# A change to a kernel

A Trainium2 kernel in raw Bass. Each change is traced through the code before it is run; then its result is given, and at the end why.

## The inputs

From the reference program:

~~~python
D_MODEL = 1024
BATCH = 1
SEQ = 256
DEPTH = 2
N_CONV_LAYERS = DEPTH // 2
N_ATTN_LAYERS = DEPTH - N_CONV_LAYERS
CONV_WIDTH = 3
HEAD_DIM = 64
N_HEADS = D_MODEL // HEAD_DIM
BRANCHES = ((128, 1), (512, 4), (2048, 16))
N_BRANCHES = len(BRANCHES)
Q_WIDTH = N_BRANCHES * N_HEADS * HEAD_DIM
D_FF = -(-8 * D_MODEL // (3 * 256)) * 256
ROPE_THETA = 10000.0
RMS_EPS = 1e-6
NEG_INF = -1e30
DEPTH_2 = 1
ATTN_HEADS = 8
HEAD_DIM_2 = D_MODEL // 16
ATTN_WIDTH = ATTN_HEADS * HEAD_DIM_2
ROPE_DIM = HEAD_DIM_2 // 4
ROPE_THETA_2 = 500000.0
MOBA_BLOCK = 256
MOBA_TOP_K = 3
QUERY_CHUNK = 64
POOL_WINDOWS = (2, 4, 8, 16)
POOL_GROUPS = len(POOL_WINDOWS)
POOL_WIDTH = D_MODEL // 2
POOL_GROUP_DIM = POOL_WIDTH // POOL_GROUPS
N_BRANCHES_2 = 2
IN_WIDTH = 3 * ATTN_WIDTH + POOL_WIDTH + N_BRANCHES_2 * D_MODEL
D_FF_2 = 2816
EPS = 1e-6
NEG_INF_2 = -1e30
_drawn_inputs = setup_inputs
def setup_inputs(seed=0):
    out = dict(first_inputs(seed))
    for name, value in second_inputs(seed + 1).items():
        if name != "x":
            out[name + "_2"] = value
    return out
def setup_inputs(seed=0):
    import zlib
    import numpy as np
    out = dict(_drawn_inputs(seed))
    spreads = {}
    factors = {'norm_mix_g_2': 8.0,
     'b_gate_2': 6.418,
     'q_norm_g_2': 8.0,
     'k_norm_g_2': 8.0,
     'pool_scale_2': 2.897,
     'norm_ffn_g_2': 7.173,
     'conv_b_2': 7.83}
    for name, (base, spread) in spreads.items():
        noise = np.random.default_rng([zlib.crc32(name.encode()), seed]).standard_normal(out[name].shape)
        drawn = base * np.exp(spread * noise) if base else spread * noise
        out[name] = __import__('jax').numpy.asarray(drawn.astype(out[name].dtype))
    for name, factor in factors.items():
        out[name] = (out[name] * factor).astype(out[name].dtype)
    return out
~~~

## The kernel

This version passes the check below. Parts that the changes do not touch are left out, as marked.

~~~python
from contextlib import ExitStack
import numpy as np
import concourse.bass as bass
from concourse import mybir
F32 = mybir.dt.float32
F32R = mybir.dt.float32r
BF16 = mybir.dt.bfloat16
I32 = mybir.dt.int32
ALU = mybir.AluOpType
ACT = mybir.ActivationFunctionType
AX = mybir.AxisListType
ds = bass.ds
P = 128
D = 1024
T = 256
KD = D // P
DFF = 2816
KF = DFF // P
HD = 64
QW = 3 * D
# ... lines 21 to 51 left out
    def n(self, j, i):
        return i * 4 + (self.n0 + j)
    def n2(self, j, i):
        return i * 8 + 2 * (self.n0 + j)
def build(nc, a, out):
# ... lines 57 to 59 left out
    with ctx:
# ... lines 61 to 63 left out
        def at(name, shape, dt, offset=None):
            size = int(np.prod(shape[1:])) * (2 if dt == BF16 else 4)
            if offset is None:
                offset = top[0]
                top[0] += (size + 31) // 32 * 32
                assert top[0] <= base + free - 64, (name, top[0] - base - free)
            names[name] = (offset, size)
            return nc.alloc_sbuf_tensor_at(name, shape, dt, offset=offset)
        def sem(name):
            return ctx.enter_context(nc.semaphore(name))
        SLOT = 3072
        raw = at("raw", [P, 4, SLOT // 2], F32)
        w_hi = at("w_hi", [P, 4, SLOT], F32R)
# ... lines 77 to 84 stand in the diff
        a_hi = at("a_hi", [P, KF, T], F32R)
# ... lines 86 to 90 left out
        g_qk = at("g_qk", [P, 2, HD], F32, m_at + 768)
        rope2 = at("rope2", [P, 2, 32], F32, m_at + 1280)
# ... lines 93 to 100 stand in the diff
        sq = at("sq", [P, 2, T], F32)
        small = at("small", [P, 80], F32)
        yg = at("yg", [P, 2, D], F32, y_at)
# ... lines 104 to 129 stand in the diff
        s_win = [at("s2", [P, 4, T + 16], F32, a_at + 4352), at("s4", [P, 3, T + 16], F32, a_at + 8704),
                 at("s8", [P, 2, T + 16], F32, a_at + 11968), at("s16", [P, 1, T + 16], F32, a_at + 14144)]
        b = a_at + 16384
# ... lines 133 to 149 left out
        ps = ctx.enter_context(nc.psum_tensor("ps", [P, 8, 512], F32))
        flat = ps[:].rearrange("p b c -> p (b c)")
# ... lines 152 to 170 left out
        def plain(w, c0=0):
            return lambda j, i: [(0, KD, 0, 256, w[:, :, ds(i * 1024 + (c0 + j * 256), 256)])]
        def attn_pieces(j, i):
            src, c0 = ((w_q, 0), (w_kv, 0), (w_kv, QW))[j]
# ... lines 175 to 199 left out
        by_name = {}
        chunk_at, landed, per_slot = [], [], [0] * 6
        for ph in phases:
# ... lines 203 to 216 left out
        product_done = sem("product_done")
        emptied = [sem(f"emptied{s}") for s in range(4)]
        x_in, x_rest_in, gain_in, ident_in = sem("x_in"), sem("x_rest_in"), sem("gain_in"), sem("ident_in")
        const_in, hybrid_in, out_stored = sem("const_in"), sem("hybrid_in"), sem("out_stored")
# ... lines 221 to 229 left out
        h_squared, h_rooted, col_set = sem("h_squared"), sem("h_rooted"), sem("col_set")
# ... lines 231 to 240 left out
        mid_ready = sem("mid_ready")
# ... lines 242 to 252 stand in the diff
        max_set = sem("max_set")
# ... lines 254 to 258 left out
        o_stored = sem("o_stored")
# ... lines 260 to 266 left out
        def slot(t, s, ph, j=0):
            return t[:, s, 0:ph.size(j)].rearrange("p (k c) -> p k c", k=ph.kts[j])
        def flat2(t):
            return t.rearrange("p k t -> p (k t)")
        class Chain:
# ... lines 272 to 277 left out
            def enter(self, i, per, first=0):
                self.i, self.per, self.start = i, per, self.count
                self.count -= first * per
                self.first = first
# ... lines 282 to 303 left out
        after = {"conv_out": 1, "down0": 2, "w_o": 3, "down1": 4, "w_out2": 5, "down2": 6}
# ... lines 305 to 308 left out
                  5: ((3, 0), (7, 4)), 6: ((4, 6), (5, 7))}
# ... lines 310 to 317 stand in the diff
        def wait_y(eng, bi, t, half):
# ... lines 319 to 327 left out
        def tok(t):
            return slice(t * P, (t + 1) * P)
# ... lines 330 to 333 left out
        rcol = small[:, 50:52]
        rparity = small[:, 42:44]
        def by_parity(t):
            return t.rearrange("p (b c) -> p c b", c=2)
        def by_token(t):
            return t[:].unsqueeze(1).to_broadcast([P, 2, T])
# ... lines 340 to 343 left out
        def run(eng, ph, body, chain=None, per=0, peel=0):
# ... lines 345 to 359 left out
        def wait_emptied(eng, ph, j, i, back=0):
# ... lines 361 to 384 left out
        def ahead(ph, j, i, split, by):
# ... lines 386 to 389 left out
                    split(p2, l2 % 4, l2 // 4)
# ... lines 391 to 400 stand in the diff
        def load_vectors(eng, g, signal):
            at_row = 0
            for name, n in VECS[g]:
# ... lines 404 to 410 left out
                eng.dma_start(vec_rows[at_row:at_row + n, g, :], src).then_inc(signal, 16)
                at_row += n
        @block.sync
        def _(sp):
            def load(ph, j, i):
                n = ph.n(j, i)
                late = (ph.empty_last and (not isinstance(i, int) or i > 0)) or (ph.name == "w_o" and j < 2)
                for part in range(2):
                    if ph.empty_last and j == 2 and not late:
                        sp.wait_ge(product_done, n - 2)
                    elif late:
                        sp.wait_ge(lo_ready, ph.n2(j, i) + (part - 7))
                    elif not isinstance(i, int) or n >= 2:
                        sp.wait_ge(lo_ready, ph.n2(j, i) + (part - 3))
                    r, flat_raw = raw_slot(ph, j, part)
                    dst = flat_raw.rearrange("p (k c) -> p k c", c=ph.cols)
                    for k0, kn, c0, cw, src in ph.part_pieces(j, i, part):
                        sp.dma_start(dst[:, k0:k0 + kn, c0:c0 + cw], src).then_inc(raw_in[r], 16)
            for half, landed_in in ((0, x_in), (1, x_rest_in)):
                c = half_cols(half)
                for t in range(2):
                    sp.dma_start(h[:, t, c], a["x"][0, t * P:(t + 1) * P, c]).then_inc(landed_in, 16)
            load(phases[0], 0, 0)
            load(phases[0], 1, 0)
            for g in range(1, len(VECS)):
# ... lines 436 to 448 stand in the diff
                l = c // KD
                sp.dma_start(g_post[:], a[name][l:l + 1, :].broadcast_to([P, D])).then_inc(post_in, 16)
            for ph in phases:
                if ph.name in ("down0", "down1"):
                    load_post(after[ph.name])
                if ph.name == "up1":
                    load_post(3)
                    sp.wait_ge(max_set, HEADS)
                    for dst, src in ((mask1, "c_mask1"), (rope2, "c_rope2"), (rcount, "c_rcount")):
                        sp.dma_start(dst[:], a[src]).then_inc(hybrid_in, 16)
                    for w, src in enumerate(("q_norm_g_2", "k_norm_g_2")):
                        sp.dma_start(g_qk[:, w, :], a[src].broadcast_to([P, HD])).then_inc(hybrid_in, 16)
# ... lines 461 to 479 left out
        def _(pe):
            def ready(ph, j, i, bank=True):
                pe.wait_ge(lo_ready, ph.n2(j, i) + 2)
                n = ph.n0 + j + (4 * i if isinstance(i, int) else 0)
                if bank and (used[n] > 0 or not isinstance(i, int)):
                    pe.wait_ge(emptied[n % 4], used[n] if isinstance(i, int) else i + used[n])
            def feature_major(ph, j, hi, lo, bank=None, kt=None, k0=0, signal=True, tile=None, middle=None):
                s = (ph.n0 + j) % 4
                bank = s if bank is None else bank
                wh, wl = slot(w_hi, s, ph), slot(w_lo, s, ph)
# ... lines 490 to 503 left out
            def feature_major_first(ph, j, hi, lo, bi):
                s = (ph.n0 + j) % 4
                wh, wl = slot(w_hi, s, ph), slot(w_lo, s, ph)
                outs = [(slice(m * P, (m + 1) * P), ps[:, s, m * T:(m + 1) * T]) for m in range(2)]
                for part in range(2):
                    k0, k1 = ph.part(j, part)
                    pe.wait_ge(hi_ready, ph.n2(j, 0) + part + 1)
                    for k in range(k0, k1):
                        pe.wait_ge(norm_hi, norm_count(bi, 0, 0, k))
                        for m, (c, o) in enumerate(outs):
                            nc.tensor.matmul(o, wh[:, k, c], hi[:, k, :], start=(k == 0 and m == 0), stop=False,
                                             skip_group_check=True)
# ... lines 516 to 574 left out
            def tokens_lo_weights(ph, j, t, ks, bank, hi, k0=0):
                wl, o = slot(w_lo, (ph.n0 + j) % 4, ph, j % 4), ps[:, bank, 0:ph.cols]
                pe.wait_ge(lo_ready, ph.n2(j, 0) + 2)
                for k in ks:
                    ins = nc.tensor.matmul(o, hi[:, k0 + k, tok(t)], wl[:, k, :], start=False, stop=(k == ks[-1]),
                                           skip_group_check=True)
                return ins
            def tokens_low(ph, j, t, ks, bank, lo, bi, k0=0):
                s = (ph.n0 + j) % 4
                wh = slot(w_hi, s, ph, j % 4)
                o = ps[:, bank, 0:ph.cols]
                for k in ks:
                    pe.wait_ge(norm_split, norm_count(bi, t, 0, k0 + k))
                    ins = nc.tensor.matmul(o, lo[:, k0 + k, tok(t)], wh[:, k, :], start=False, stop=(k0 + k == KD - 1),
                                           skip_group_check=True)
                return ins
# ... lines 591 to 597 left out
            def turn_x_pairs(bi, half):
                pe.wait_ge(h_set, h_count(bi, 1, half))
                for k in range(4):
                    for t in range(2):
                        c, c0 = half * 512 + k * P, k % 2 * T + t * P
# ... lines 603 to 605 left out
            def row(bi):
                pe.wait_ge(consts_set, 1)
                pe.wait_ge(diag_set, ROW_INDEX[bi] + 1)
                for t in range(2):
                    ins = nc.tensor.matmul(ps[:, ROW_BANK[bi], t * P:(t + 1) * P], ones[:], diag[bi][:, t, :], start=True,
                                           stop=True, skip_group_check=True)
                ins.then_inc(row_done, 1)
            def turn_pair(ph, u, p, guard=True):
# ... lines 614 to 616 left out
                for m in range(2):
                    for t in range(2):
                        c0 = m * T + t * P
                        ins = nc.tensor.transpose(ps[:, 4 + p, c0:c0 + P], mid_t[:, p, t, m * P:(m + 1) * P], ident[:])
                ins.then_inc(act_turned, 1)
            def token_major(ph, j, t, bank, hi, lo, signal=0, tile=None, done=product_done, parity=False):
                s = (ph.n0 + j) % 4
                wh, wl = slot(w_hi, s, ph), slot(w_lo, s, ph)
                o = ps[:, bank, 0:384]
                for k in range(KD):
                    if tile:
                        tile(k)
                    if parity:
                        high, low = by_parity(hi[:, k, :])[:, t, :], by_parity(lo[:, k, :])[:, t, :]
                    else:
                        high, low = hi[:, k, tok(t)], lo[:, k, tok(t)]
                    nc.tensor.matmul(o, high, wh[:, k, :], start=(k == 0), stop=False)
                    nc.tensor.matmul(o, high, wl[:, k, :], start=False, stop=False)
                    ins = nc.tensor.matmul(o, low, wh[:, k, :], start=False, stop=(k == KD - 1))
                if signal:
                    ins.then_inc(done, signal)
# ... lines 638 to 654 left out
            def turn_probs(src, at_, n):
                for kt in range(2):
                    for g in range(n):
                        for qt in range(kt, 2):
                            s0 = g * P if qt == 0 else n * P + g * 256 + kt * P
                            d0 = at_ + (g * 256 + qt * P if kt == 0 else n * 256 + g * P)
                            ins = nc.tensor.transpose(flat[:, d0:d0 + P], src[:, s0:s0 + P], ident[:])
                ins.then_inc(prob_turned, 1)
            def turn_parity():
# ... lines 664 to 693 stand in the diff
                            for block in range(4):
                                s0, d0 = hh * 1024 + qt * 512 + block * P, S_AT + hh * 1024 + block * T + qt * P
                                ins = nc.tensor.transpose(flat[:, d0:d0 + P], prob[:, s0:s0 + P], ident[:])
                    ins.then_inc(prob_turned, 1)
# ... lines 698 to 705 stand in the diff
                                f = slice(hh * HD, (hh + 1) * HD)
                                p0 = hh * 1024 + ((kt * T) if g == 0 else (g + 1) * T + kt * P)
                                o0 = O_AT if g == 0 else O_AT + kt * P
                                w = T if g == 0 else P
                                ins = nc.tensor.matmul(flat[f, o0:o0 + w], v_tok[:, kt, g * P + hh * HD:g * P + (hh + 1) * HD],
# ... lines 711 to 722 stand in the diff
                if first:
                    ready(ph, 0, i, bank=False)
                    tokens_high(ph, 0, 0, range(KD), banks[0], m_hi, 2)
# ... lines 726 to 751 stand in the diff
# ... lines 752 to 754 left out
# ... lines 755 to 790 stand in the diff
                                                  ident[:])
                ins.then_inc(qk_turned, 1)
# ... lines 793 to 1047 left out
        def _(act):
# ... lines 1049 to 1204 left out
                                         scale=QSCALE, accum_out=small[:, at_[2] + t:at_[2] + t + 1]).then_inc(exped, 1)
# ... lines 1206 to 1212 stand in the diff
                        softmax_exp(prob[:, c:c + 1024], (slice(0, 512), slice(512, 1024)), q * 2 + hh, SOFT2[hh])
# ... lines 1214 to 1225 stand in the diff
                    else:
                        split(ph, j, i + 1)
                def store_y():
                    act.wait_ge(head_done, q)
                    nc.scalar.activation(by_parity(y[:, ds(q - 1, 1), :].rearrange("p o t -> p (o t)")),
                                         flat[:, O_AT:O_AT + T].rearrange("p (c b) -> p c b", c=2), ACT.Copy)\
                        .then_inc(o_stored, 1)
                if tail:
# ... lines 1234 to 1236 left out
                    act.wait_ge(o_stored, 7)
                    nc.scalar.activation(m_hi[:, 6, :], y[:, 6, :], ACT.Copy).then_inc(o_hi, 1)
# ... lines 1239 to 1243 left out
                    nc.scalar.activation(by_parity(m_hi[:, 7, :]), flat[:, O_AT:O_AT + T].rearrange("p (c b) -> p c b", c=2),
# ... lines 1245 to 1270 stand in the diff
                    act.wait_ge(product_done, qk_chunk(k) + 1)
                    if k > 0:
                        act.wait_ge(qk_summed, k)
                    if k == 0:
                        act.wait_ge(col_set, 2 * 4 + 2)
# ... lines 1276 to 1279 left out
                elif what == "root":
                    act.wait_ge(qk_summed, k + 1)
                    nc.scalar.activation(small[:, 16:24], small[:, 8:16], ACT.Sqrt, bias=small[:, 0:1],
                                         scale=1.0 / HD).then_inc(qk_rooted, 1)
# ... lines 1284 to 1440 left out
        def _(dve):
            link = Chain(dve, v_seq)
# ... lines 1443 to 1464 left out
            def gain_y(bi, t, half):
# ... lines 1466 to 1470 left out
                if half == 0:
                    nc.vector.tensor_scalar(small[:, 68 + t:69 + t], small[:, 64 + t:65 + t], 1.0 / D, EPS, ALU.mult,
                                            ALU.add).then_inc(bias_set, 1)
            def residual(bi, t):
                dve.wait_ge(y_rooted, 2 * (bi - 1) + t + 1)
                link(nc.vector.reciprocal(small[:, 72 + t:73 + t], small[:, 70 + t:71 + t]))
                for half in range(2):
                    c = half_cols(half)
                    nc.vector.scalar_tensor_tensor(out=h[:, t, c], in0=yg[:, t, c], scalar=small[:, 72 + t:73 + t],
                                                   in1=h[:, t, c], op0=ALU.mult, op1=ALU.add).then_inc(h_set, 1)
            def invert(bi, t):
                dve.wait_ge(h_rooted, 2 * bi + t + 1)
                nc.vector.reciprocal(rcol[:, t:t + 1], small[:, 48 + t:49 + t]).then_inc(col_set, 1)
            def norm_lows(bi, t):
                for r in range(len(bounds[bi][1])):
                    for half in range(2):
# ... lines 1487 to 1497 stand in the diff
                    ins = nc.vector.tensor_scalar(diag[bi][:, t, :], ident[:], rcol[:, t:t + 1], None, ALU.mult)
                ins.then_inc(diag_set, 1)
            def set_row(bi):
                dve.wait_ge(row_done, ROW_INDEX[bi] + 1)
                link(nc.vector.tensor_copy(rstd[:], ps[:, ROW_BANK[bi], 0:T]))
            def boundary(bi, prev):
# ... lines 1504 to 1515 left out
                split(*next_chunk(prev, n + 1))
# ... lines 1517 to 1525 stand in the diff
            n_vec = sum(n for g in VECS for _, n in g)
# ... lines 1527 to 1536 left out
            set_diag(0)
# ... lines 1538 to 1546 stand in the diff
                    link(nc.vector.scalar_tensor_tensor(out=ang[:], in0=turns[:], scalar=-part, in1=ang[:],
                                                        op0=ALU.mult, op1=ALU.add))
# ... lines 1549 to 1552 left out
                nc.vector.tensor_scalar(ang[:], ang[:], PI_SAFE, -PI_SAFE, ALU.min, ALU.max).then_inc(angle_set, 1)
# ... lines 1554 to 1618 left out
            def normalise(src, spans, c, at_):
                dve.wait_ge(exped, c * 2 + 2)
                link(nc.vector.reciprocal(small[:, at_[3]:at_[3] + 2], small[:, at_[2]:at_[2] + 2]))
                for t, cols in enumerate(spans):
# ... lines 1623 to 1651 stand in the diff
                               q * 2 + hh, SOFT2[hh])
# ... lines 1653 to 1655 left out
                def split_next(j):
                    if last:
                        split(*next_chunk(ph, ph.count + j))
                    else:
# ... lines 1660 to 1671 stand in the diff
                    split(w_o_, 2, 0, parts=(0,))
# ... lines 1673 to 1682 left out
                    nc.vector.tensor_tensor(by_parity(m_lo[:, 7, :]), flat[:, O_AT:O_AT + T].rearrange("p (c b) -> p c b", c=2),
# ... lines 1684 to 1715 stand in the diff
                nc.vector.tensor_tensor(flat2(m_lo[:, k0:k1, :]), flat2(y[:, k0:k1, :]), flat2(m_hi[:, k0:k1, :]),
                                        ALU.subtract).then_inc(o_split, k1 - k0)
            def hybrid_qkv(r):
# ... lines 1719 to 1724 left out
                if r > 0:
                    dve.wait_ge(qk_turned, TURNS + r)
# ... lines 1727 to 1742 left out
                def table(c0, n):
                    return rope2[:, :, c0:c0 + n].unsqueeze(2).to_broadcast([P, 2, 4, n])
# ... lines 1745 to 1777 left out
            def emit(ph):
# ... lines 1779 to 1840 left out
                elif name == "qkv":
# ... lines 1842 to 1848 stand in the diff
# ... lines 1849 to 2010 left out
def constants():
# ... lines 2012 to 2015 left out
    by_parity = np.arange(T).reshape(T // 2, 2).T.reshape(T)
    parts = [np.where((k <= q) & (q - k <= w) & ((q - k) % d == 0), 0.0, NEG).astype(np.float32)[by_parity][:, by_parity]
             for w, d in BRANCHES]
    mask3 = np.concatenate([p[c, 0:T] if g == 0 else p[c, c] for c in (slice(0, P), slice(P, T))
                            for g, p in enumerate(parts)], axis=1)
# ... lines 2021 to 2027 stand in the diff
    c, s = np.cos(ang), np.sin(ang)
    rope2 = np.concatenate([c, c, -s, s], axis=1).astype(np.float32).reshape(2, P, 4 * r).transpose(1, 0, 2).copy()
# ... lines 2030 to 2053 left out
~~~

## The check

Each version is built for the chip and then run in the instruction-level simulator with its race detector on. The run must end, and the outputs must be finite and agree with the reference within bounds. A version can fail by a data race, a semaphore race, a deadlock, NaN or inf, wrong values, a read of memory that it has not written, or a refusal by the build. The simulator fills memory that was never written with NaN and refuses most reads of bytes that still belong to an earlier tile. The race detector takes semaphore waits and drains, with what follows from them, as order. Queue order serves between TensorE's matmuls and transposes, except in the row-tile case below; on another engine it does not order a compute instruction's write after an earlier compute instruction's read, whatever the distance. It also counts as data races, when nothing orders them, two engines on one PSUM bank and 32-partition quadrant, reads included; two matmuls from different row tiles of one tiling mode into one bank and quadrant; and two Pool instructions in which different Q7 cores both read or both write the same 16 partitions, the cores being counted from each operand's start partition. A wait on an engine's compute instruction covers its earlier compute instructions. Most reads of SBUF or PSUM bytes last written under another tensor's name are refused, padding included.

## Change 1, to the kernel above

~~~diff
--- before.py
+++ after.py
@@ -77,8 +77,8 @@
         raw_v = at("raw_v", [P, 2, SLOT // 2], F32, names["w_hi"][0] + SLOT * 4)
         w_lo = at("w_lo", [P, 4, SLOT], F32R)
         h = at("h", [P, 2, D], F32)
-        x_hi = at("x_hi", [P, KD, T], F32R)
-        x_lo = at("x_lo", [P, KD, T], F32R)
+        x_both = at("x_both", [P, 2, KD * T], F32R)
+        x_hi, x_lo = (x_both[:, w, :].rearrange("p (k t) -> p k t", k=KD) for w in range(2))
         y_at = top[0]
         y = at("y", [P, KD, T], F32)
         a_at = top[0]
@@ -93,8 +93,8 @@
         rcount = at("rcount", [P, 4, 16], F32, m_at + 1536)
         ident = at("ident", [P, P], F32)
         ones = at("ones", [P, P], F32)
-        cos = at("cos", [P, 2, HD], F32)
-        sin = at("sin", [P, 2, HD], F32)
+        cos = at("cos", [P, T], F32)
+        sin = at("sin", [P, T], F32)
         vec = at("vec", [P, 308], F32)
         rstd = at("rstd", [P, T], F32)
         acc = at("acc", [P, 2, T], F32)
@@ -104,26 +104,28 @@
         g_post = at("g_post", [P, D], F32, names["acc"][0])
         mid_t = at("mid_t", [P, 2, 2, T], F32, y_at)
         diag = {bi: at(f"diag{bi}", [P, 2, P], F32, y_at + o) for bi, o in ((0, 7168), (4, 4096), (5, 7168))}
+        diag[2] = at("diag2", [P, 2, P], F32, a_at + 30720 + 6144)
         mid = at("mid", [P, 2, 2, T], F32, y_at)
         gate = at("gate", [P, 2, 2, T], F32, y_at + 4096)
         up = at("up", [P, 2, T + 2], F32, a_at + 8192)
         cv = at("cv", [P, 2, T], F32, a_at + 8192 + 2080)
         vec_rows = at("vec_rows", [P, 4, P], F32, a_at + 8192)
-        pos_i = at("pos_i", [P, 2], I32, a_at + 14336)
-        pos_f = at("pos_f", [P, 2], F32, a_at + 14368)
-        invf = at("invf", [P, HD], F32, a_at + 14400)
-        ang = at("ang", [P, 2, HD], F32, a_at + 14656)
-        turns = at("turns", [P, 2, HD], F32, a_at + 15168)
-        wrap = at("wrap", [P, 2, HD], F32, a_at + 15680)
+        invf = at("invf", [P, 1], F32, a_at + 14304)
+        pos_i = at("pos_i", [P, T], I32, a_at + 14336)
+        pos_f = at("pos_f", [P, T], F32, a_at + 15360)
+        ang = at("ang", [P, T], F32, a_at + 16384)
+        turns = at("turns", [P, T], F32, a_at + 17408)
+        wrap = at("wrap", [P, T], F32, a_at + 18432)
         e = a_at
-        m_hi = at("m_hi", [P, KD, T], F32R, e)
-        kT = at("kT", [P, 3, T], F32, e + 8192)
-        qT = at("qT", [P, 3, T], F32, e + 11264)
+        m_both = at("m_both", [P, 2, 5632], F32R, e)
+        m_hi, m_lo = (m_both[:, w, 0:KD * T].rearrange("p (k t) -> p k t", k=KD) for w in range(2))
+        qkT = at("qkT", [P, 6, T], F32, e + 8192)
         v_tok = at("v_tok", [P, 2, 3 * P], F32, e + 14336)
-        rope_a = at("rope_a", [P, 2, 3 * P], F32, e + 17408)
-        m_lo = at("m_lo", [P, KD, T], F32R, e + 22528)
         prob = at("prob", [P, 2048], F32, e + 30720)
-        rope_b = at("rope_b", [P, 3 * P], F32, names["acc"][0])
+        qk_raw = at("qk_raw", [P, 4, 3 * P], F32, e + 30720)
+        rot_s = at("rot_s", [P, 3, 2, T], F32, names["w_lo"][0] + SLOT * 4)
+        rot_x = at("rot_x", [P, 2, T], F32, names["w_lo"][0] + SLOT * 4 + 6144)
+        rot_t = at("rot_t", [P, 2, T], F32, names["w_lo"][0] + SLOT * 4 + 8192)
         assert e + 39936 <= a_end
         gates = at("gates", [P, 16, T], F32, a_at)
         u_pad = at("u_pad", [P, 4, T + 16], F32, a_at)
@@ -242,11 +244,14 @@
         mid_hi = sem("mid_hi")
         mid_split = sem("mid_split")
         zeroed = sem("zeroed")
-        tile_a_done = sem("tile_a_done")
+        tile_done = sem("tile_done")
+        raw_copied = sem("raw_copied")
+        qk_summed_up = sem("qk_summed_up")
+        qk_swapped = sem("qk_swapped")
+        low_copied = sem("low_copied")
         parity_turned = sem("parity_turned")
         roped = sem("roped")
         qk_turned = sem("qk_turned")
-        qk_stored = sem("qk_stored")
         va_stored = sem("va_stored")
         v_stored = sem("v_stored")
         scored = sem("scored")
@@ -310,8 +315,8 @@
         SQUARE_BANK = {1: (2, 1), 2: (0, 1), 3: (4, 6), 4: (0, 1)}
         TURN_BANK = {1: ((2, 3), (4, 6)), 2: ((4, 5), (6, 7)), 3: ((4, 5), (6, 7)), 4: ((4, 5), (6, 7))}
         PAIR_TURN = {5: ((1, 5), (2, 6))}
-        ROW_BANK = {0: 6, 4: 7, 5: 7}
-        ROW_INDEX = {0: 0, 4: 1, 5: 2}
+        ROW_BANK = {0: 6, 2: 7, 4: 7, 5: 7}
+        ROW_INDEX = {0: 0, 2: 1, 4: 2, 5: 3}
         pair0 = {"up0": 0, "up1": 11}
         def y_count(bi, t, half):
             return 4 * (bi - 1) + Y_ORDER[bi].index((t, half)) + 1
@@ -391,10 +396,10 @@
             else:
                 split(ph, (j + by) % 4, i + (j + by) // 4)
         N_CONST = 16 * (sum(len(g) for g in VECS[1:]) + 3)
-        TILE_BANK, TILE_BANK_0 = (0, 1, 2, 0, 1, 2), (0, 1, 2, 3, 4, 5)
+        TILE_BANK_0, V_BANK = (0, 1, 2, 3, 4, 5), (0, 1)
         S_AT = 3 * 512
         O_AT = 7 * 512 + 256
-        TURNS = 4 * 8
+        ROPES, TURNS = 3 * 8, 2
         HEADS, PAIRS = 16, 8
         PAIR_S, PAIR_O = (4, 6), 5
         SOFT2 = ((2, 4, 6, 10), (32, 34, 36, 38))
@@ -436,13 +441,12 @@
                 load_vectors(sp, g, const_in)
             for dst, src in ((mask3, "c_mask3"), (invf, "c_invf")):
                 sp.dma_start(dst[:], a[src]).then_inc(const_in, 16)
-            with nc.allow_non_contiguous_dma(reason="256 positions"):
-                sp.dma_start(pos_i[:], a["positions"].rearrange("o (t p) -> p (o t)", p=P)).then_inc(const_in, 16)
+            sp.dma_start(pos_i[:], a["positions"].broadcast_to([P, T])).then_inc(const_in, 16)
             def load_post(bi):
                 if bi == 1:
                     sp.wait_ge(up_set, 4)
                 elif bi == 3:
-                    sp.wait_ge(roped, TURNS)
+                    sp.wait_ge(roped, ROPES)
                 else:
                     sp.wait_ge(yg_set, 4 * (bi - 1))
                 name, c = bounds[bi][0]
@@ -664,30 +668,43 @@
                 pe.wait_ge(col_set, 2 * 2 + 2)
                 for t in range(2):
                     for c in range(2):
-                        ins = nc.tensor.matmul(ps[t * HD:t * HD + HD, 7, c:c + 1], by_parity(ident[:])[:, c, :], rcol[:, t:t + 1],
+                        ins = nc.tensor.matmul(ps[t * HD:t * HD + HD, 7, T + c:T + c + 1], by_parity(ident[:])[:, c, :], rcol[:, t:t + 1],
                                                start=True, stop=True, skip_group_check=True)
                 ins.then_inc(parity_turned, 1)
+            def feature_tile(ph, j, g, bank, both):
+                s = (ph.n0 + j) % 4
+                wh, wl = slot(w_hi, s, ph), slot(w_lo, s, ph)
+                c, o = tok(g), ps[:, bank, :].rearrange("p (w t) -> p w t", w=2)
+                for k in range(KD):
+                    x = both[:, :, k * T:(k + 1) * T]
+                    nc.tensor.matmul(o, wh[:, k, c], x, start=(k == 0), stop=False, skip_group_check=True)
+                    ins = nc.tensor.matmul(o[:, 0, :], wl[:, k, c], x[:, 0, :], start=False, stop=(k == KD - 1),
+                                           skip_group_check=True)
+                return ins
             def attn_step(i, project, attend):
                 ph, q = by_name["qkv"], i - 1
                 first = isinstance(i, int) and i == 0
                 tail = isinstance(i, int) and i == 8
-                banks = TILE_BANK_0 if first else TILE_BANK
+                second = isinstance(i, int) and i == 1
+                banks = TILE_BANK_0
                 def score():
                     if isinstance(i, int) and i == 1:
                         pe.wait_ge(v_stored, 1)
-                    pe.wait_ge(qk_stored, q * 4 + 4)
+                    pe.wait_ge(roped, q * 3 + 3)
                     for qt in range(2):
                         for g in range(3):
                             k = slice(0, T) if g == 0 else tok(qt)
                             for hh in range(2):
                                 f = slice(hh * HD, (hh + 1) * HD)
                                 o0 = S_AT + hh * 1024 + qt * 512 + (0, 256, 384)[g]
-                                ins = nc.tensor.matmul(flat[:, o0:o0 + k.stop - k.start], qT[f, g, tok(qt)], kT[f, g, k],
+                                ins = nc.tensor.matmul(flat[:, o0:o0 + k.stop - k.start], qkT[f, g, tok(qt)], qkT[f, 3 + g, k],
                                                        start=True, stop=True, skip_group_check=True)
                                 if (qt, g) == (1, 2):
                                     ins.then_inc(scored, 1)
                 def turn_p():
                     pe.wait_ge(max_set, q * 2 + 2)
+                    if not (isinstance(i, int) and i == 1):
+                        pe.wait_ge(o_stored, q)
                     for hh in range(2):
                         pe.wait_ge(prob_set, q * 2 + (hh + 1))
                         for qt in range(2):
@@ -698,8 +715,6 @@
                 def value(q):
                     pe.wait_ge(prob_stored, q + 1)
                     pe.wait_ge(v_stored, q + 1)
-                    if not (isinstance(q, int) and q == 0):
-                        pe.wait_ge(o_stored, q)
                     for g in range(3):
                         for kt in range(2):
                             for hh in range(2):
@@ -711,12 +726,35 @@
                                                        prob[:, p0:p0 + w], start=(g == 0 and kt == 0), stop=(g == 2),
                                                        skip_group_check=True)
                     ins.then_inc(head_done, 1)
-                def turn(n):
-                    pe.wait_ge(roped, i * 4 + (n + 1))
-                    for g in range(3):
-                        ins = nc.tensor.transpose(ps[:, banks[n], g * P:(g + 1) * P], rope_a[:, n % 2, g * P:(g + 1) * P],
-                                                  ident[:])
+                def turn_raw(w):
+                    pe.wait_ge(raw_copied, 3 + w)
+                    for t in range(2):
+                        for g in range(3):
+                            c = (w * 3 + g) * T + t * P
+                            ins = nc.tensor.transpose(flat[:, c:c + P], qk_raw[:, 2 * w + t, g * P:(g + 1) * P], ident[:])
                     ins.then_inc(qk_turned, 1)
+                def project_tile(m):
+                    j, g, bank = m // 3, m % 3, m % 3
+                    if g == 0:
+                        ready(ph, j, i, bank=False)
+                    if m >= 3:
+                        pe.wait_ge(qk_summed_up, i * 6 + (m - 2))
+                    elif second:
+                        pe.wait_ge(qk_summed_up, 2 * m + 2)
+                    elif m == 2:
+                        pe.wait_ge(qk_summed_up, i * 6)
+                    else:
+                        pe.wait_ge(v_stored if m else va_stored, i)
+                    ins = feature_tile(ph, j, g, bank, x_both if j else m_both)
+                    ins.then_inc(product_done if g == 2 else tile_done, 1)
+                def value_tile(t):
+                    if t == 0:
+                        ready(ph, 2, i, bank=False)
+                    pe.wait_ge(qk_summed_up, i * 6 + (4 + t))
+                    if t == 0:
+                        token_major(ph, 2, 0, V_BANK[0], x_hi, x_lo, signal=1, done=tile_done, parity=True)
+                    else:
+                        token_major(ph, 2, 1, V_BANK[1], x_hi, x_lo, signal=2, parity=True)
                 def out_tiles(j, t, ks, first=False, last=False):
                     return tokens(by_name["w_o"], j, t, ks, Y_BANK[3][t][j % 2], m_hi, m_lo, k0=j // 2 * 4, first=first,
                                   last=last)
@@ -726,26 +764,26 @@
                     turn_x(2, 1, 0)
                     tokens_low(ph, 0, 0, range(4), banks[0], m_lo, 2)
                     turn_x(2, 1, 1)
-                    tokens_low(ph, 0, 0, range(4, KD), banks[0], m_lo, 2).then_inc(tile_a_done, 1)
+                    tokens_low(ph, 0, 0, range(4, KD), banks[0], m_lo, 2).then_inc(tile_done, 1)
                     tokens_hi_weights(ph, 1, 0, range(KD), banks[2], x_hi, x_lo, 2, 1)
-                    tokens_lo_weights(ph, 1, 0, range(KD), banks[2], x_hi).then_inc(tile_a_done, 1)
+                    tokens_lo_weights(ph, 1, 0, range(KD), banks[2], x_hi).then_inc(tile_done, 1)
                     tokens_high(ph, 0, 1, range(KD), banks[1], m_hi, 2)
                     tokens_low(ph, 0, 1, range(KD), banks[1], m_lo, 2).then_inc(product_done, 1)
                     token_major(ph, 1, 1, banks[3], x_hi, x_lo, signal=1, tile=tile_in(2, 1, 1))
                     ready(ph, 2, i, bank=False)
+                    row(2)
                     turn_parity()
-                    token_major(ph, 2, 0, banks[4], x_hi, x_lo, signal=1, done=tile_a_done, parity=True)
-                    turn(0)
-                    turn(1)
+                    turn_raw(0)
+                    token_major(ph, 2, 0, banks[4], x_hi, x_lo, signal=1, done=tile_done, parity=True)
+                    turn_raw(1)
                     token_major(ph, 2, 1, banks[5], x_hi, x_lo, signal=2, parity=True)
-                    turn(2)
-                    turn(3)
                 elif tail:
                     value(q - 1)
                     score()
                     w = by_name["w_o"]
                     pe.wait_ge(o_split, 6)
                     pe.wait_ge(v_stored, 8)
+                    pe.wait_ge(qk_summed_up, 6 * 8)
                     pe.wait_ge(lo_ready, w.n2(0, 0) + 2)
                     out_tiles(0, 0, range(4), first=True)
                     out_tiles(0, 1, range(4), first=True).then_inc(product_done, 1)
@@ -755,36 +793,25 @@
                     out_tiles(1, 0, range(4), first=True)
                     value(q)
                 else:
-                    if isinstance(i, int) and i == 1:
-                        ready(ph, 0, i, bank=False)
-                        pe.wait_ge(qk_stored, 1)
-                        token_major(ph, 0, 0, banks[0], m_hi, m_lo, signal=1, done=tile_a_done)
+                    if second:
+                        project_tile(0)
+                        project_tile(1)
                         score()
                     else:
                         value(q - 1)
                         score()
-                        ready(ph, 0, i, bank=False)
-                        token_major(ph, 0, 0, banks[0], m_hi, m_lo, signal=1, done=tile_a_done)
-                    pe.wait_ge(va_stored, i)
-                    token_major(ph, 0, 1, banks[1], m_hi, m_lo, signal=1)
-                    turn(0)
-                    ready(ph, 1, i, bank=False)
-                    pe.wait_ge(v_stored, i)
-                    token_major(ph, 1, 0, banks[2], x_hi, x_lo, signal=1, done=tile_a_done)
+                        project_tile(0)
+                        project_tile(1)
+                    project_tile(2)
+                    project_tile(3)
                     turn_p()
-                    turn(1)
-                    pe.wait_ge(qk_stored, i * 4 + 1)
-                    token_major(ph, 1, 1, banks[3], x_hi, x_lo, signal=1)
-                    turn(2)
-                    ready(ph, 2, i, bank=False)
-                    pe.wait_ge(qk_stored, i * 4 + 2)
-                    token_major(ph, 2, 0, banks[4], x_hi, x_lo, signal=1, done=tile_a_done, parity=True)
-                    turn(3)
-                    pe.wait_ge(qk_stored, i * 4 + 3)
-                    token_major(ph, 2, 1, banks[5], x_hi, x_lo, signal=2, parity=True)
+                    project_tile(4)
+                    project_tile(5)
+                    value_tile(0)
+                    value_tile(1)
             def hybrid_turn(r):
                 bk = qk_chunk(r) % 4
-                pe.wait_ge(roped, TURNS + r + 1)
+                pe.wait_ge(roped, ROPES + r + 1)
                 for t in range(2):
                     for w in range(2):
                         ins = nc.tensor.transpose(ps[:, bk + 4 * t, w * P:(w + 1) * P], qk[:, t, w * P:(w + 1) * P],
@@ -1206,7 +1233,6 @@
             def attn_step(i, project, attend, last=False):
                 ph, q = by_name["qkv"], i - 1
                 tail, w_o_ = not project, by_name["w_o"]
-                banks = TILE_BANK if attend else TILE_BANK_0
                 def exps():
                     for hh in range(2):
                         c = hh * 1024
@@ -1214,12 +1240,21 @@
                 def turned():
                     act.wait_ge(prob_turned, q + 1)
                     nc.scalar.activation(prob[:], flat[:, S_AT:S_AT + 2048], ACT.Copy).then_inc(prob_stored, 1)
-                def store(n):
-                    act.wait_ge(qk_turned, i * 4 + (n + 1))
-                    dst = qT if n < 2 else kT
-                    nc.scalar.activation(dst.rearrange("p g (c t b) -> p g c t b", c=2, t=2)[:, :, :, n % 2, :],
-                                         ps[:, banks[n], 0:384].rearrange("p (g b c) -> p g c b", g=3, c=2), ACT.Copy)\
-                        .then_inc(qk_stored, 1)
+                def copy_low(m):
+                    if m % 3 == 2:
+                        act.wait_ge(product_done, ph.n(m // 3, i) + 1)
+                    else:
+                        act.wait_ge(tile_done, i * 5 + (m // 3 * 2 + m % 3 - 1))
+                    act.wait_ge(roped, i * 3 + (m // 2 - 2))
+                    nc.scalar.activation(rot_s[:, m // 2, m % 2, :], ps[:, m % 3, T:2 * T], ACT.Copy).then_inc(low_copied, 1)
+                def swap(n):
+                    act.wait_ge(qk_summed_up, i * 6 + (2 * n + 2))
+                    if not (isinstance(i, int) and i == 0 and n == 0):
+                        act.wait_ge(roped, i * 3 + n)
+                    for f in range(0, P, 32):
+                        o = f ^ 32
+                        ins = nc.scalar.activation(rot_x[f:f + 32, :, :], rot_s[o:o + 32, n, :, :], ACT.Copy)
+                    ins.then_inc(qk_swapped, 1)
                 def split_next(j):
                     if last:
                         split(*next_chunk(ph, ph.count + j))
@@ -1245,26 +1280,37 @@
                                          ACT.Copy).then_inc(o_hi, 1)
                 elif not attend:
                     split_next(0)
+                    swap(0)
                     split_next(1)
-                    for n in range(4):
-                        store(n)
+                    swap(1)
+                    swap(2)
                 else:
+                    second = isinstance(i, int) and i == 1
                     split(ph, 2, i, parts=(0,))
-                    if not (isinstance(i, int) and i == 1):
+                    if not second:
                         store_y()
                     split(ph, 2, i, parts=(1,))
+                    if second:
+                        copy_low(0)
+                        copy_low(1)
                     exps()
-                    store(0)
+                    if not second:
+                        copy_low(0)
+                        copy_low(1)
+                    swap(0)
+                    copy_low(2)
                     split_next(0)
+                    copy_low(3)
                     if last:
                         act.wait_ge(product_done, ph.n(0, i) + 1)
                         act.wait_ge(o_stored, 6)
                         nc.scalar.activation(flat2(m_hi[:, 0:6, :]), flat2(y[:, 0:6, :]), ACT.Copy).then_inc(o_hi, 6)
+                    swap(1)
                     turned()
-                    store(1)
+                    copy_low(4)
+                    copy_low(5)
+                    swap(2)
                     split_next(1)
-                    store(2)
-                    store(3)
             def hybrid_part(what, k):
                 if what == "square":
                     bk = qk_chunk(k) % 4
@@ -1487,11 +1533,10 @@
                         dve.wait_ge(norm_hi, norm_count(bi, t, r, 4 * half + 3))
                         for k in range(4 * half, 4 * half + 4):
                             low(bi, t, r, k)
-            def scale_tables(t):
-                dve.wait_ge(col_set, 2 * 2 + t + 1)
+            def scale_tables():
                 dve.wait_ge(table_set, 2)
-                nc.vector.tensor_scalar(cos[:, t, :], cos[:, t, :], rcol[:, t:t + 1], None, ALU.mult)
-                link(nc.vector.tensor_scalar(sin[:, t, :], sin[:, t, :], rcol[:, t:t + 1], None, ALU.mult))
+                nc.vector.tensor_tensor(cos[:], cos[:], rstd[:], ALU.mult)
+                link(nc.vector.tensor_tensor(sin[:], sin[:], rstd[:], ALU.mult))
             def set_diag(bi):
                 dve.wait_ge(col_set, 2 * bi + 2)
                 for t in range(2):
@@ -1517,9 +1562,6 @@
                 norm_lows(bi, 1)
                 for t in range(1 if bi == 4 else 0, 2):
                     invert(bi, t)
-                if bi == 2:
-                    for t in range(2):
-                        scale_tables(t)
                 if bi == 4:
                     set_diag(bi)
             n_first = sum(n for _, n in VECS[0])
@@ -1538,9 +1580,7 @@
             def angles():
                 dve.wait_ge(const_in, N_CONST)
                 link(nc.vector.tensor_copy(pos_f[:], pos_i[:]))
-                for t in range(2):
-                    ins = nc.vector.tensor_scalar(ang[:, t, :], invf[:], pos_f[:, t:t + 1], None, ALU.mult)
-                link(ins)
+                link(nc.vector.tensor_scalar(ang[:], pos_f[:], invf[:, 0:1], None, ALU.mult))
                 link(nc.vector.tensor_scalar(turns[:], ang[:], 1.0 / (2 * np.pi), ROUND, ALU.mult, ALU.add))
                 link(nc.vector.tensor_scalar(turns[:], turns[:], ROUND, None, ALU.subtract))
                 for part in TWO_PI_PARTS:
@@ -1623,29 +1663,33 @@
                     ins = nc.vector.tensor_scalar(src[:, cols], src[:, cols], small[:, at_[3] + t:at_[3] + t + 1], None,
                                                   ALU.mult)
                 ins.then_inc(prob_set, 1)
-            def rope(i, n, banks):
-                ph, t = by_name["qkv"], n % 2
+            def copy_raw(n, bank):
+                w, t = n // 2, n % 2
                 if t == 0:
-                    dve.wait_ge(tile_a_done, i * 3 + (n // 2 + 1))
+                    dve.wait_ge(tile_done, w + 1)
                 else:
-                    dve.wait_ge(product_done, ph.n(n // 2, i) + 1)
+                    dve.wait_ge(product_done, by_name["qkv"].n(w, 0) + 1)
+                nc.vector.tensor_copy(qk_raw[:, n, :], ps[:, bank, 0:384]).then_inc(raw_copied, 1)
+            def copy_turned(n):
+                dve.wait_ge(qk_turned, 1 if n == 0 else 2)
+                nc.vector.tensor_copy(rot_s[:, n].rearrange("p j t -> p (j t)"), ps[:, n, :]).then_inc(qk_summed_up, 2)
+            def sum_tile(i, m):
+                dve.wait_ge(low_copied, i * 6 + (m - 5))
+                nc.vector.tensor_tensor(rot_s[:, m // 2, m % 2, :], ps[:, m % 3, 0:T], rot_s[:, m // 2, m % 2, :], ALU.add)\
+                    .then_inc(qk_summed_up, 1)
+            def rope(i, n):
+                dve.wait_ge(qk_summed_up, i * 6 + (2 * n + 2))
                 if not (isinstance(i, int) and i == 0 and n == 0):
-                    dve.wait_ge(roped, i * 4 + n)
-                if not (isinstance(i, int) and i == 0 and n < 2):
-                    dve.wait_ge(qk_turned, i * 4 + (n - 1))
-                x_ = ps[:, banks[n], 0:384].rearrange("p (g c) -> p g c", c=HD)
-                o = rope_a[:, t].rearrange("p (g c) -> p g c", c=HD)
-                w = rope_b[:].rearrange("p (g c) -> p g c", c=HD)
-                half = HD // 2
-                def table(tab, c0, n_):
-                    return tab[:, t, c0:c0 + n_].unsqueeze(1).to_broadcast([P, 6, n_])
-                nc.vector.tensor_tensor(o, x_, table(cos, 0, HD), ALU.mult)
-                nc.vector.tensor_tensor(w[:, :, 0:half], x_[:, :, half:HD], table(sin, 0, half), ALU.mult)
-                link(nc.vector.tensor_tensor(w[:, :, half:HD], x_[:, :, 0:half], table(sin, half, half), ALU.mult))
-                nc.vector.tensor_tensor(rope_a[:, t], rope_a[:, t], rope_b[:], ALU.add).then_inc(roped, 1)
+                    dve.wait_ge(roped, i * 3 + n)
+                nc.vector.tensor_tensor(rot_t[:], rot_s[:, n], by_token(cos), ALU.mult)
+                dve.wait_ge(qk_swapped, i * 3 + (n + 1))
+                link(nc.vector.tensor_tensor(rot_x[:], rot_x[:], by_token(sin), ALU.mult))
+                nc.vector.tensor_tensor(qkT[:, 2 * n:2 * n + 2, :].rearrange("p j (c b) -> p j c b", c=2),
+                                        rot_t[:].rearrange("p j (b c) -> p j c b", c=2),
+                                        rot_x[:].rearrange("p j (b c) -> p j c b", c=2), ALU.add).then_inc(roped, 1)
             def attn_step(i, project, attend, last=False):
                 ph, q, w_o_ = by_name["qkv"], i - 1, by_name["w_o"]
-                banks = TILE_BANK if attend else TILE_BANK_0
+                banks = TILE_BANK_0
                 def max_of(hh):
                     c = hh * 1024
                     masked_max(prob[:, c:c + 1024], mask3, ((slice(0, 512), S_AT + c), (slice(512, 1024), S_AT + c + 512)),
@@ -1660,12 +1704,12 @@
                         split(ph, j, i + 1)
                 def store_v(t):
                     if t == 0:
-                        dve.wait_ge(tile_a_done, q * 3 + 3)
+                        dve.wait_ge(tile_done, q * 5 + 3)
                         if not (isinstance(i, int) and i == 1):
                             dve.wait_ge(head_done, q)
                     else:
                         dve.wait_ge(product_done, ph.n(3, q) + 1)
-                    v_bank = (TILE_BANK_0 if isinstance(i, int) and i == 1 else TILE_BANK)[4 + t]
+                    v_bank = TILE_BANK_0[4 + t] if isinstance(i, int) and i == 1 else V_BANK[t]
                     nc.vector.tensor_scalar(v_tok[:, t, :], ps[:, v_bank, 0:384], rparity[:, t:t + 1], None, ALU.mult)\
                         .then_inc(v_stored if t else va_stored, 1)
                 if not project:
@@ -1684,32 +1728,49 @@
                                             by_parity(m_hi[:, 7, :]), ALU.subtract)\
                         .then_inc(o_split, 1)
                 elif not attend:
-                    rope(i, 0, banks)
+                    for n in (0, 2, 1):
+                        copy_raw(n, banks[n])
                     split(ph, 2, i)
-                    rope(i, 1, banks)
+                    set_diag(2)
+                    copy_raw(3, banks[3])
+                    copy_turned(0)
+                    set_row(2)
+                    scale_tables()
                     split_next(0)
-                    rope(i, 2, banks)
+                    rope(i, 0)
+                    copy_turned(1)
+                    copy_turned(2)
                     dve.wait_ge(parity_turned, 1)
-                    link(nc.vector.tensor_copy(rparity, ps[:, 7, 0:2]))
-                    rope(i, 3, banks)
+                    link(nc.vector.tensor_copy(rparity, ps[:, 7, T:T + 2]))
+                    rope(i, 1)
+                    rope(i, 2)
                 else:
+                    second = isinstance(i, int) and i == 1
                     store_v(0)
                     store_v(1)
-                    if isinstance(i, int) and i == 1:
+                    if second:
                         split(ph, 1, i)
+                        sum_tile(i, 0)
+                        sum_tile(i, 1)
                     max_of(0)
                     max_of(1)
                     split(ph, 2, i, parts=(0,))
-                    rope(i, 0, banks)
+                    if not second:
+                        sum_tile(i, 0)
+                        sum_tile(i, 1)
                     scale(0)
                     scale(1)
-                    rope(i, 1, banks)
+                    rope(i, 0)
+                    sum_tile(i, 2)
                     split(ph, 2, i, parts=(1,))
+                    sum_tile(i, 3)
                     split_next(0)
-                    rope(i, 2, banks)
+                    rope(i, 1)
+                    sum_tile(i, 4)
                     if last:
                         output_low(0, 6)
-                    rope(i, 3, banks)
+                    sum_tile(i, 5)
+                    rope(i, 2)
                     split_next(1)
             def output_low(k0, k1):
                 dve.wait_ge(o_hi, k1)
@@ -1842,7 +1903,7 @@
                     attn_step(0, True, False)
                     attn_step(1, True, True)
                     with dve.Fori(2, 7) as i:
-                        link.enter(i, 8, first=2)
+                        link.enter(i, 7, first=2)
                         attn_step(i, True, True)
                         link.leave(5)
                     attn_step(7, True, True, last=True)
@@ -2021,7 +2082,7 @@
     mask1 = np.concatenate(additive(k <= q), axis=1)
     half = HD // 2
     f = (np.float32(10000.0) ** (-np.arange(half, dtype=np.float32) / np.float32(half))).astype(np.float32)
-    invf = np.broadcast_to(np.concatenate([-f, f]), (P, HD)).copy()
+    invf = np.concatenate([-f, f, -f, f])[:, None].copy()
     r = HD // 8
     f2 = (np.float32(500000.0) ** (-np.arange(r, dtype=np.float32) / np.float32(r))).astype(np.float32)
     ang = (np.arange(T, dtype=np.float32)[:, None] * f2[None, :]).astype(np.float32)
~~~

### Trace

1. Hunks in order.
- x_hi/x_lo become halves of `x_both` [P,2,2048] F32R.
- cos/sin become [P,T]; same 1024 B per name as [P,2,64], doubled from 512 B.
- `diag[2]` at a_at+36864; pos/ang/turns/wrap widen and all but `pos_i` move; `m_both` [P,2,5632] covers e..e+45056; `qkT` e+8192; `qk_raw` over `prob`; `rot_s/rot_x/rot_t` in w_lo slot 1.
- Semaphores: tile_done, raw_copied, qk_summed_up, qk_swapped, low_copied; qk_stored is gone.
- ROW_BANK[2]=7; TILE_BANK gone, V_BANK=(0,1); ROPES=24, TURNS=2.
- Positions are broadcast; load_post(3) waits ROPES.
- PE: parity columns T+c, feature_tile, turn_raw, project_tile, value_tile, attn_step.
- ACT: copy_low, swap. DVE: scale_tables, copy_raw, copy_turned, sum_tile, rope, `link.enter(i, 7)`.
- constants: invf becomes [128,1].

2. m_both aliasing. `m_both[:, w, 0:KD*T]`: w=1 starts at 5632*4=22528 B, which was m_lo's old place; its view ends at e+30720. The tensor's declared extent is 45056 B, ending e+45056, past the asserted e+39936. qkT at e+8192..14336 and v_tok at 14336..17408 lie in the gap of w=0 (8192..22528). Only views 0:2048 are used, so the named bytes read are written through m_both. Does the declared extent exceed SBUF? `at` with an explicit offset makes no assertion; a_end is left out, and a_hi is KF*T*4=22*256*4=22528 B, so if a_lo follows, the region is 45056 B, equal to the m_both extent. It fits.

3. diag2 at a_at+36864..37888. qk_raw occupies e+30720 to +36864 (4*384*4=6144). They are disjoint. prob spans 30720..38912, so prob overwrites diag2 and qk_raw later. Who writes prob first? max_of at step 1 on DVE, after scored; score waits `roped >= 3` at q=0. roped 3 follows copy_turned(2), which waited qk_turned 2, so the qk_raw reads are over; row(2) precedes turn_raw on PE. This closes.

4. SBUF growth: cos and sin go from 512 to 1024 B each, +1024 in total. ang etc. are overlays: wrap ends a_at+19456. invf is 4 B at 14304, ahead of 14336. vec_rows is 8192..10240, cv ends 12320. What else lies near 14304..19456 is partly unseen: mask3 is allocated elsewhere. m_hi is written over none of these; v_tok at 14336..17408 is written in step 1, qkT in step 0 after scale_tables waits table_set. The total cannot be formed.

5. Does rot_s in w_lo slot 1 collide with weights? Slot 1 is bytes SLOT*4=12288..24576 of w_lo. rot_s is 3*2*256*4=6144, rot_x 2048, rot_t 2048: end 10240 within 12288. Which qkv chunk uses slot 1? n=i*4+n0+j, slot (n0+j)%4. raw_v likewise uses w_hi slot 2-level space at `names["w_hi"][0] + SLOT*4`, so slot width matters: w_hi is [P,4,SLOT], each slot 3072 floats; 8 kts*384=3072 for qkv fills the slot completely. raw_v, 2*1536 F32, sits in w_hi slot 1, 12288 B. So slot 1 is the unused fourth slot while qkv runs (3 chunks per 4-step), and the passing kernel already places raw_v in w_hi slot 1. With n0%4==2, j=0,1,2 take slots 2,3,0. w_lo slot 1 is then free during qkv. The previous phase's reads of w_lo slot 1 must be over before copy_turned(0): that DVE write follows the wait qk_turned, a PE instruction issued after all earlier products, and a wait on a PE instruction covers its earlier ones. The next phase, w_o, splits chunk j into slot (n0+j)%4; with per=4 its slots depend on n0. The tail DVE `split(w_o_, 2, 0, parts=(0,))` and ACT split_next(0)/(1) at i=7 `next_chunk(ph, ph.count+j)`, j=0,1, take slots left out here; w_o j=0 is next n0. If qkv's n0%4=2 and qkv counts four numbers per step, w_o's chunk 0 is slot 2, chunk 1 slot 3, chunk 2 slot 0, chunk 3 slot 1. Chunk 3 would come in the tail, after the last rope, if the order holds. The printed lines keep chunks 0 and 1 only in step 7. This closes as far as shown.

6. Partition legality of swap: `rot_x[f:f+32]` from `rot_s[o:o+32]`, o=f^32: starts 0/32/64/96 with 32 partitions on ACT. Single-input activation between quadrants; the held rule concerns Vector only. Start partitions at 32-multiples are allowed for these 32 partitions. Four instructions, last increments; a wait on it covers earlier ones. Semantics: head of 64 rows, halves of 32 exchanged. invf = [-f,f,-f,f]: sin of -angle for the first half: out = x1 cos − x2 sin. It fits.

7. feature_tile legality. Moving operand [P, 2, 256] from both: N=512 in one bank, strided by row 2048 or 5632 elements within the partition; legal steps. `o` [P,2,256] spans the whole bank. Column w=1 gets wh·x_lo, w=0 gets wh·x_hi plus wl·x_hi. start at k==0 with the whole bank; the second matmul, start=False, on half adds. stop only on the w=0 half. x slice `both[:, :, k*T:(k+1)*T]` within 2048 for m_both: fine. Both F32R written through F32R views. Numbers match the original three-product sum once sum_tile adds halves.

8. Tile counts. Steady step i: tiles m=0..5; g==2 (m=2,5) increments product_done, m=0,1,3,4 tile_done: 4; value_tile(0) tile_done: 5; value_tile(1) product_done by 2. product_done per step 1+1+2=4. Step 0: tile_done 1 (j0 t0), 2 (j1 t0), 3 (v t0) = 3, not 5. copy_low waits `i*5 + (m//3*2 + m%3 - 1)`: i=1, m=0: 5-1=4, true value after first tile 3+1=4. m=1:5, true. m=3: 5+2-1=6, true. m=4: 7. store_v(0) at i: `q*5+3`: q=0: 3; q=1: 8, after step 1: 3+5=8. Right. Step-0 tile order: copy_raw(0) tile_done 1, copy_raw(2) tile_done 2, copy_raw(1) product_done n(0,0)+1, copy_raw(3) n(1,0)+1. Right.

9. qk_summed_up. Step 0: copy_turned(0..2) add 2 each: 6. Step i: sum m → i*6+m+1. rope(i,n) waits i*6+2n+2. Project_tile m>=3 waits i*6+m-2: bank m%3 of m-3, sum done number i*6+(m-3)+1. That also follows low_copied. i second: m waits 2m+2: m=0: 2, bank 0 read by copy_turned(0); m=1: 4; m=2: 6. Banks 0..2 in step 0 hold turn_raw output (w*3+g)*256 columns = banks 0..2. Right. But turn_raw(0) writes columns 0..768, banks 0 and half of 1, over projections that copy_raw must have read: waits raw_copied 3, i.e. copies 0,2,1, banks 0,2,1. Good. turn_raw(1) writes 768..1536, banks 1,2, waits raw_copied 4. Does turn_raw(1) collide with copy_turned(0), bank 0? No: bank 1's upper half and bank 2. copy_turned(0) waits qk_turned 1 and reads bank 0 only.

10. V at banks 4,5 in step 0, row in bank 7, parity columns T..T+1 of bank 7. row(2) writes bank 7 columns 0..255 in t steps; turn_parity follows with start=True. Could turn_parity collide with set_row reading bank 7? set_row waits row_done index 1 then reads ps[:,7,0:T]; turn_parity is issued right after row(2) on PE and writes bank 7 columns 256.. across partitions 0-127 quadrants. `row` increments row_done at its last matmul; turn_parity's matmuls follow with no wait on set_row. DVE read of bank 7 is after row_done only; but between them DVE does copy_raw(3) and copy_turned(0), the latter waiting qk_turned ≥1, raised by turn_raw(0), issued on PE after turn_parity. A wait on turn_raw's instruction covers earlier ones, so parity writes are complete before set_row. DVE sequence: `copy_turned(0)` then `set_row(2)`: closed. set_diag precedes row; deadlock? turn_raw(0) waits raw_copied 3, before set_diag on DVE; row needs diag_set 2, after split(ph,2,0), and `ready(ph,2)` waits lo_ready from it. copy_raw(3) needs product_done j1 t1, issued on PE before row. No cycle. ROW_INDEX 1: diag_set count 2 after bi 0 and 2; later bi 4, 5 shift to 2, 3. Was bank 7 clean? x turns at TURN_BANK[2] (6,7) are read before; row waits diag_set, after DVE invert and norm lows; ACT hi-reads of bank 7 are covered through norm_hi waits by norm_lows. Fine.

11. rparity: copied under link then rope(0,1). store_v uses it in step 1. rstd on step 0: set_row link'd; scale_tables uses it. Link count inside loop: 7 against 8: links per looped attn_step: previously rope had 1×4 plus max/normalise 4 = 8; now 3 + 4 = 7. Right.

12. Bank reuse in step i≥2: m=0 waits va_stored ≥ i: store_v(0) at step i reads bank 0 as v tile; va_stored = i after step i. m=1 waits v_stored ≥ i, bank 1. m=2 waits i*6: bank 2's last read was m=5 of i-1: sum is i*6. Right. value_tile(t) waits i*6+4+t: t=0: sum m=3 (bank 0), t=1: m=4 (bank 1). ok.

13. Deadlock in step 1/i. PE: value(q-1), score, tiles 0,1,2,3, turn_p, 4,5. Tile 3 needs sum_tile 0; DVE: store_v, max_of (needs scored), sum 0,1 (needs low_copied), scale (needs exped). ACT: store_y, exps, copy_low 0,1, swap(0), which waits sum 1; rope 0 needs swap. ACT copy_low(2) waits tile 2; `roped >= i*3+(m//2-2)`: m=2: i*3-1, so rope(i-1,1) done. DVE sum_tile(2) after rope 0. ACT copy_low(3) needs tile 3, needs sum 0: done. swap(1) waits summed i*6+4: sum 3 after split(...) parts; ok, roped i*3+1. turned needs prob_turned: turn_p after tile 3; then copy_low(4): tile 4 needs sum 1*… i*6+2: done. Step 1 order on PE: tiles 0,1 first, then score, whose roped≥3 is from step 0; DVE sums before max. ACT copy_low before exps. No cycle. In step 1 the DVE store_v(1) needs V from step 0: fine.

14. qkT overwrite: rope(i,0) writes qkT while score(i) reads it for q=i-1. rope(i,0) follows max_of(0..1), which waited scored: the last `scored` covers all. DVE waits scored inside masked_max (unseen), max_of(1) reads hh=1 scores. hh=1 increments last. Closed. rope n covers qkT[2n:2n+2], j=0..5: q g0..2 then k; matches 3+g.
copy_low's rot_s[n] write versus rope(i-1,n) and swap reads: swap is ACT, earlier: ACT write after ACT read needs order; roped(i-1,n) followed qk_swapped by wait. m=0: roped i*3-2 = rope(i-1,0). Good.

15. rot_t write-after-read: roped i*3+n covers earlier rope's final add. rot_x swap the same. DVE multiply on rot_x waits qk_swapped; final add reads rot_t: link after multiply covers it. sum_tile in-place PSUM+SBUF, cross-engine waits by low_copied. PSUM collisions: ACT copy_low reads bank m%3 while PE writes others; sum after copy. PE tile m waits on sum. Copy_low(1) and sum_tile(0): different banks.

16. value(q) moved its wait to the turn_p before it: value(q-1) at step i writes O_AT; prior store_y of q-2 finished: turn_p at step i-1 waited o_stored ≥ i-2, which is the store at step i-1 of y q-2. That closes the loop; tail's value(7) follows value(6) at the tail; an order is needed, as the removed wait `o_stored >= 7` gave: value(q=7) overwrites O_AT, and ACT's store_y for head 6 reads bank 7. Tail PE: value(q-1), score, out_tiles..., then lines left out, `value(q)`. turn_p() in the tail would wait `o_stored >= 7` if it stands in the left-out lines before value(q); prob must be transposed there, as value needs prob_stored 8 from ACT's turned, which waits prob_turned 8, produced by turn_p. So it must. Closed.

17. Bank 7 in step 1: rparity and set_row reads by DVE before value(0) at step 2: v_stored waits. Step 1 score writes banks 3..6; bank 3 read by copy_raw(3), before roped 3; banks 4,5 (V): step 1 waits v_stored 1. Fine.

18. swap in step 0: waits qk_summed_up 2n+2, and roped n. ACT split_next(1) between swaps; DVE split_next(0) before rope 0: lo_ready pairs. ACT swap(0) waits copy_turned(0), before DVE's split_next(0). DVE split_next(0) may need the hi of chunk 0 from ACT split_next(0), issued first. Fine. ROPES=24 matches 3*8, TURNS=2 plus hybrid r.

19. Table setup: ang = pos*invf[:,0]; float32 as before; the activations for cos and sin, in left-out lines, use whole tiles. const counts: mask3, invf, positions still 3. broadcast_to([P,T]) of [1,256]: contiguous last dim. g_post lies at names["acc"]; load_post(2) occurs... rope_b formerly held acc; now unused, so load_post(3) is only later. diag2's region a_at+36864: up-phase a_lo reads by PE precede via down products. Fine.

20. Forecast: all traced counts close. The riskiest access is rot_s in w_lo slot 1; `rot_s` first written in copy_turned after qk_turned, while slot assignment is partly unseen. Next is bank 7, closed by copy_turned(0)'s wait before set_row. A pass is forecast.

Verdict before the run: it passes the check (chance of passing: 72 in 100).

### Result

The version passed the check. It also gave the right result on a Trainium2 chip.

## Why change 1 passed

A near version read memory that it had not written, or went out of bounds:

~~~text
RuntimeError: Attempt to read data for sbuf tensor m_both_93 (id: 51) accessed memory that's potentially conflicting with
  - m_hi_92 (line 71, 
~~~

From that version to this one:

~~~diff
--- before.py
+++ after.py
@@ -78,7 +78,6 @@
         w_lo = at("w_lo", [P, 4, SLOT], F32R)
         h = at("h", [P, 2, D], F32)
-        x_hi = at("x_hi", [P, KD, T], F32R)
-        x_lo = at("x_lo", [P, KD, T], F32R)
-        x_both = at("x_both", [P, 2, KD * T], F32R, names["x_hi"][0])
+        x_both = at("x_both", [P, 2, KD * T], F32R)
+        x_hi, x_lo = (x_both[:, w, :].rearrange("p (k t) -> p k t", k=KD) for w in range(2))
         y_at = top[0]
         y = at("y", [P, KD, T], F32)
@@ -119,9 +118,8 @@
         wrap = at("wrap", [P, T], F32, a_at + 18432)
         e = a_at
-        m_hi = at("m_hi", [P, KD, T], F32R, e)
         m_both = at("m_both", [P, 2, 5632], F32R, e)
+        m_hi, m_lo = (m_both[:, w, 0:KD * T].rearrange("p (k t) -> p k t", k=KD) for w in range(2))
         qkT = at("qkT", [P, 6, T], F32, e + 8192)
         v_tok = at("v_tok", [P, 2, 3 * P], F32, e + 14336)
-        m_lo = at("m_lo", [P, KD, T], F32R, e + 22528)
         prob = at("prob", [P, 2048], F32, e + 30720)
         qk_raw = at("qk_raw", [P, 4, 3 * P], F32, e + 30720)
~~~

The easiest place to break is `feature_tile`. Its moving operand `both[:, :, k * T:(k + 1) * T]` spans the high and the low half, so both must lie at a fixed step inside one tensor, while other code writes and reads them as `m_hi` and `m_lo`.

In this version `m_hi, m_lo = (m_both[:, w, 0:KD * T].rearrange(...) ...)` makes them views. With w=1 starting at 5632*4 = 22528 bytes, where `m_lo` used to stand, every write and read carries the name `m_both`. `x_hi` and `x_lo` are views of `x_both` in the same way.

The near version allocated `m_hi` and `m_lo` separately and laid `m_both` over them. Its message refuses a read of `m_both_93` that conflicts with `m_hi_92`. The likely read is `project_tile` for j=0 in step 1, which passes `m_both` to `feature_tile`; the message does not name the instruction. `x_both` over `x_hi` and `x_lo` had the same form, but that read comes later, at j=1, and was not reached.

The deciding rule is the check's: most reads of SBUF or PSUM bytes last written under another tensor's name are refused. The bytes would have held the intended values, so this is the checker's rule. The near version on a chip: not run.

The trace in hindsight. The forecast was right. Step 2 decided it: "the named bytes read are written through m_both". `x_both` got no such step, and step 20 ranked `rot_s` as riskiest instead.

Step 1 is false: "same 1024 B per name as [P,2,64]". That shape is 2*64*4 = 512 B, as step 4 has it.

Step 2's "if a_lo follows", step 5's n0%4=2, step 11's link count for the maxima, step 14's wait inside `masked_max` and step 16's `turn_p` in the tail rested on left-out lines. The pass shows no fault from them in the simulator run, and the chip run gave the right result. It does not prove the guessed values.

To carry over. When one operand is widened to span two buffers, check that both are views of the same allocated tensor; most reads through a second name of bytes last written under another tensor's name are refused by this check even where the addresses match.
